# A change to a kernel

A Trainium2 kernel in raw Bass. Each change is traced through the code before it is run; then its result is given, and at the end why.

## The inputs

From the reference program:

~~~python
D_MODEL = 1024
BATCH = 1
SEQ = 512
DEPTH = 1
N_MIXERS = 4
N_SSD_LAYERS = (DEPTH + N_MIXERS - 1) // N_MIXERS
N_GLA_LAYERS = (DEPTH + N_MIXERS - 2) // N_MIXERS
N_RWKV_LAYERS = (DEPTH + N_MIXERS - 3) // N_MIXERS
N_S5_LAYERS = (DEPTH + N_MIXERS - 4) // N_MIXERS
DEEPNORM_ALPHA = (2 * DEPTH) ** 0.25
DEEPNORM_BETA = (8 * DEPTH) ** -0.25
LN_EPS = 1e-5
RMS_EPS = 1e-5
SSD_D_INNER = 2 * D_MODEL
SSD_HEAD_DIM = 64
SSD_N_HEADS = SSD_D_INNER // SSD_HEAD_DIM
SSD_N_GROUPS = 4
SSD_D_STATE = 128
SSD_CONV = 4
SSD_CHUNK = 64
SSD_CONV_DIM = SSD_D_INNER + 2 * SSD_N_GROUPS * SSD_D_STATE
SSD_IN_DIM = SSD_D_INNER + SSD_CONV_DIM + SSD_N_HEADS
GLA_N_HEADS = 4
GLA_D_K = D_MODEL // 2
GLA_D_V = D_MODEL
GLA_GATE_RANK = 16
GLA_TAU = 16.0
GLA_CHUNK = 64
GLA_IN_DIM = 2 * GLA_D_K + 2 * GLA_D_V + GLA_GATE_RANK
RWKV_HEAD_DIM = 64
RWKV_N_HEADS = D_MODEL // RWKV_HEAD_DIM
RWKV_DECAY_LORA = 64
RWKV_A_LORA = 64
RWKV_GATE_LORA = 160
RWKV_GN_EPS = 64e-5
TOP_K = 2
~~~

The reference program's inputs, by name, type and shape:

~~~text
x: float32 [1, 512, 1024]
c: float32 [1, 1024]
ada_w: float32 [1, 1024, 6144]
ada_b: float32 [1, 6144]
ln1_g: float32 [1, 1024]
ln1_b: float32 [1, 1024]
ln2_g: float32 [1, 1024]
ln2_b: float32 [1, 1024]
ssd_w_in: float32 [1, 1024, 5152]
ssd_conv_w: float32 [1, 4, 3072]
ssd_conv_b: float32 [1, 3072]
ssd_dt_bias: float32 [1, 32]
ssd_a_log: float32 [1, 32]
ssd_d: float32 [1, 32]
ssd_norm_g: float32 [1, 2048]
ssd_w_out: float32 [1, 2048, 1024]
gla_w_in: float32 [0, 1024, 3088]
gla_w_gate: float32 [0, 16, 512]
gla_b_gate: float32 [0, 512]
gla_norm_g: float32 [0, 1024]
gla_w_out: float32 [0, 1024, 1024]
rwkv_mu: float32 [0, 6, 1024]
rwkv_w_in: float32 [0, 3, 1024, 1024]
rwkv_w0: float32 [0, 1024]
rwkv_w_w1: float32 [0, 1024, 64]
rwkv_w_w2: float32 [0, 64, 1024]
rwkv_a0: float32 [0, 1024]
rwkv_w_a1: float32 [0, 1024, 64]
rwkv_w_a2: float32 [0, 64, 1024]
rwkv_w_g1: float32 [0, 1024, 160]
rwkv_w_g2: float32 [0, 160, 1024]
rwkv_k_k: float32 [0, 1024]
rwkv_k_a: float32 [0, 1024]
rwkv_r_k: float32 [0, 16, 64]
rwkv_gn_g: float32 [0, 1024]
rwkv_gn_b: float32 [0, 1024]
rwkv_w_out: float32 [0, 1024, 1024]
s5_w_in: float32 [0, 1024, 1024]
s5_a_re: float32 [0, 64, 64]
s5_a_im: float32 [0, 64, 64]
s5_log_dt: float32 [0, 64]
s5_b_re: float32 [0, 64, 64, 16]
s5_b_im: float32 [0, 64, 64, 16]
s5_c_re: float32 [0, 64, 16, 64]
s5_c_im: float32 [0, 64, 16, 64]
s5_d: float32 [0, 1024]
s5_w_glu: float32 [0, 1024, 2048]
s5_w_out: float32 [0, 1024, 1024]
moe_w_up: float32 [1, 16, 1024, 2048]
moe_w_down: float32 [1, 16, 1024, 1024]
router_w: float32 [1024, 16]
router_b: float32 [16]
~~~

## The kernel

This version passes the check below. Parts that the changes do not touch are left out, as marked.

~~~python
from contextlib import ExitStack
import numpy as np
import concourse.bass as bass
from concourse import mybir
F32 = mybir.dt.float32
F32R = mybir.dt.float32r
I32 = mybir.dt.int32
ALU = mybir.AluOpType
ACT = mybir.ActivationFunctionType
AX = mybir.AxisListType
ds = bass.ds
P = 128
D = 1024
T = 512
DC = D // P
TT = T // P
G = 4
# ... lines 18 to 27 left out
E = 16
EG = 4
ROUNDS = T // P
ALPHA = 2.0 ** 0.25
EPS = 1e-5
MU = DC + DC // 2
CONSTS = 16
RING = 4
AHEAD = 8
ROWS = 2 * T
BLOCKS = ROUNDS * E
def build(nc, x, c, ada_w, ada_b, ln1_g, ln1_b, ln2_g, ln2_b, w_in, conv_w, conv_b, dt_bias, a_log,
          d_skip, norm_g, w_out, w_up, w_down, router_w, router_b, out):
    ctx = ExitStack()
    with ctx:
        def space(stack, name, words, dtype):
            whole = stack.enter_context(nc.sbuf_tensor(name, [P, words], dtype))
            top = [0]
            def place(n, at=None):
                if at is None:
                    at = top[0]
                    top[0] += n
                assert at + n <= words, (name, at + n)
                return whole[:, at:at + n]
            place.top = top
            return place
        def sem(name):
            return ctx.enter_context(nc.semaphore(name))
        place = space(ctx, "both", 10174 + TT, F32)
# ... lines 57 to 59 left out
        before = place(P)
# ... lines 61 to 77 left out
        elast = place(HG * G * TT).rearrange("p (j n) -> p j n", j=HG)
        oacc = place(TT * D).rearrange("p (t n) -> p t n", t=TT)
# ... lines 80 to 87 left out
        nblk_i = ctx.enter_context(nc.sbuf_tensor("nblk_i", [1, 2], I32))
        h2d = nc.dram_tensor("h2d", (T, D), F32).ap()
        ydram = nc.dram_tensor("ydram", (ROWS, D), F32).ap()
        half = ExitStack()
        place = space(half, "early", 8 * D, F32)
# ... lines 93 to 98 stand in the diff
        ysplit = place(2 * 4 * T).rearrange("p (s k t) -> p s k t", s=2, k=4)
        acg = place(G * T).rearrange("p (g t) -> p g t", g=G)
        every8r = place(HG)
        place = space(half, "ssd", 23724, F32)
# ... lines 103 to 148 left out
        rows = place(2 * P, m_at + 256).rearrange("p (s n) -> p s n", s=2)
        dtv = [place(T, m_at + 512 * (i + 1)) for i in range(5)]
# ... lines 151 to 157 stand in the diff
        pieces += [hid, sgate]
        xt = place(TT * D).rearrange("p (t n) -> p t n", t=TT)
        lnr = place(2 * D).rearrange("p (a n) -> p a n", a=2)
        ring_at = place.top[0]
        ring = place(RING * 2 * D).rearrange("p (u n) -> p u n", u=RING)
        lnr2 = ring[:, 0, :].rearrange("p (a n) -> p a n", a=2)
        ytok = place(TT * D, ring_at + 2 * D).rearrange("p (t n) -> p t n", t=TT)
        x1 = oacc
        h2f = [oacc[:, t, :] for t in range(TT)]
        xg = place(D)
        yblk = place(D)
        xfull = yblk.rearrange("p (k s) -> p k s", k=DC)
# ... lines 170 to 173 left out
        tab = place(TT * (BLOCKS + 2) * 5).rearrange("p (t b c) -> p t b c", t=TT, c=5)
        wslot = place(BLOCKS + 2)
# ... lines 176 to 184 left out
        place = space(half, "moe_r", 21200, F32R)
        wr = place(RING * 4 * D).rearrange("p (u s n) -> p u s n", u=RING, s=2)
        xe = place(2 * DC * P).rearrange("p (s k t) -> p s k t", s=2, k=DC)
        hT = place(2 * DC * P).rearrange("p (s k t) -> p s k t", s=2, k=DC)
# ... lines 189 to 191 left out
        place = space(half, "moe_i", 2 * (BLOCKS + 2) + 2, I32)
        idx = place(2 * (BLOCKS + 2)).rearrange("p (b c) -> p b c", c=2)
        gix = place(1)
        six = place(1)
        half.close()
        ps = ctx.enter_context(nc.psum_tensor("ps", [P, 8, 512], F32))
        bank = lambda i: ps[:, i, :]
        bank4 = lambda i: ps[:, i, :].rearrange("p (c t) -> p c t", c=4)
        def sems(names):
            return [sem(n) for n in names.split()]
        ld_c, ld_small, ld_x, ld_wdt, ld_b0, ld_bg, ld_x2, ld_ln, ld_r, ld_out = sems("ld_c ld_small ld_x ld_wdt ld_b0 ld_bg ld_x2 ld_ln ld_r ld_out")
        s_const, s_cact, s_acc0, s_adaA, s_modp, s_accw, s_rowp, s_rowc = sems("s_const s_cact s_acc0 s_adaA s_modp s_accw s_rowp s_rowc")
        s_xtp, s_hraw, s_hinh, s_hinl, s_hinv = sems("s_xtp s_hraw s_hinh s_hinl s_hinv")
        s_dth, s_dtl, s_dtp, s_dtv, s_pre, s_prea = sems("s_dth s_dtl s_dtp s_dtv s_pre s_prea")
        s_tokp, s_tok, s_elp, s_el = sems("s_tokp s_tok s_elp s_el")
        s_uh, s_ul, s_unit = sems("s_uh s_ul s_unit")
        s_cv0, s_tap, s_cv, s_silu, s_gtap, s_zc, s_zs = sems("s_cv0 s_tap s_cv s_silu s_gtap s_zc s_zs")
        s_cb, s_cbm, s_btr, s_btok, s_xtr, s_xdt, s_xw, s_gc = sems("s_cb s_cbm s_btr s_btok s_xtr s_xdt s_xw s_gc")
        s_st, s_stu, s_stm = sems("s_st s_stu s_stm")
        s_abc, s_seg, s_dec, s_e, s_m, s_ch = sems("s_abc s_seg s_dec s_e s_m s_ch")
        s_y, s_y1, s_yz, s_sq, s_sqs, s_ms = sems("s_y s_y1 s_yz s_sq s_sqs s_ms")
        s_var, s_sqrt, s_rs, s_yh, s_yl = sems("s_var s_sqrt s_rs s_yh s_yl")
        s_out, s_oacc, s_adau, s_bc, s_bcu, s_accz = sems("s_out s_oacc s_adau s_bc s_bcu s_accz")
        s_adap, s_modt, s_rwp, s_rws, s_rwc, s_wo, s_prex, s_xfa, s_xfd, s_diag = sems("s_adap s_modt s_rwp s_rws s_rwc s_wo s_prex s_xfa s_xfd s_diag")
        s_n, s_fold, s_var1, s_sd1, s_shift, s_nrm, s_half, s_done = sems("s_n s_fold s_var1 s_sd1 s_shift s_nrm s_half s_done")
        s_h2f, s_x1p, s_xg0, s_first = sems("s_h2f s_x1p s_xg0 s_first")
# ... lines 218 to 234 stand in the diff
        ctx.enter_context(nc.allow_non_contiguous_dma("columns of a few constants"))
        block = ctx.enter_context(nc.Block())
        def groups(run, body, last):
            with run.Fori(0, G - 1) as g:
                body(g)
            last(G - 1)
# ... lines 241 to 245 left out
        def unit_x(g, i):
            return i if isinstance(g, int) and g == 0 else TU * g + (i - TU + XU + ZU)
        def unit_o(g, q, last):
# ... lines 249 to 256 stand in the diff
            adaA_v = ada_w.rearrange("l (p k) n -> p (l k) n", k=DC)
            for k in range(DC):
# ... lines 259 to 262 left out
                if k == DC - 3:
                    for t in range(TT):
                        sp.dma_start(oacc[:, t, :], x[0, t * P:(t + 1) * P, :]).then_inc(ld_x, 16)
            w_v = w_in.rearrange("l (k p) n -> p (l k) n", p=P)
            def load_tile(u, slot, col):
                if not (isinstance(u, int) and u < 2):
# ... lines 269 to 278 left out
            def mod_piece(k):
                if k == 2:
                    sp.wait_ge(s_silu, NT * G)
                elif k == 3:
                    sp.wait_ge(s_y, 4 * G)
                elif k == 4:
                    sp.wait_ge(s_ms, G)
                sp.dma_start(pieces[k], adaA_v[:, k, ds((G - 1) * D + 2 * D, D)]).then_inc(ld_adaA[k], 16)
            def last_turn():
                g = G - 1
# ... lines 289 to 306 left out
                sp.wait_ge(s_st, 3 * G)
                sp.dma_start(rw, router_w.rearrange("(k p) e -> p k e", p=P)).then_inc(ld_r, 16)
                sp.wait_ge(s_unit, unit_z(G - 1, ZU))
# ... lines 310 to 342 left out
            up_v = w_up.rearrange("l e (k p) n -> (l e) p k n", p=P)
            dn_v = w_down.rearrange("l e (k p) n -> (l e) p k n", p=P)
            def load_up(e, i):
                sp.dma_start(ring[:, i % RING, :], up_v[ds(e, 1), :, i, :].rearrange("a p n -> p (a n)")).then_inc(ld_w[i % RING], 16)
# ... lines 347 to 378 stand in the diff
            sp.wait_ge(s_wl, moe_unit(nblk, RING - 3))
            for i, row in enumerate((ln2_g, ln2_b)):
                sp.dma_start(lnr2[:, i, :], row[0:1, :].broadcast_to([P, D])).then_inc(ld_ln, 16)
            sp.wait_ge(s_first, 1)
            for t in range(TT):
                sp.dma_start(xt[:, t, :], ydram[t * P:(t + 1) * P, :]).then_inc(ld_first, 16)
            sp.wait_ge(s_wl, moe_unit(nblk, RING - 1))
            sp.wait_ge(ld_sc, 16 * nblk + 16)
            for t in range(TT):
                sp.dma_start(ytok[:, t, :], ydram[T + t * P:T + (t + 1) * P, :]).then_inc(ld_y[t], 16)
            for t in range(TT):
                sp.wait_ge(s_done, t + 1)
                sp.dma_start(out[0, t * P:(t + 1) * P, :], xt[:, t, :]).then_inc(ld_out, 16)
            sp.wait_ge(ld_out, 16 * TT)
        @block.gpsimd
        def _(pool):
# ... lines 395 to 405 left out
            sel_of(gmask, ALU.is_ge, 0, [[-HG, G]], 1).then_inc(s_const, 1)
# ... lines 407 to 409 left out
            pool.affine_select(out=gmask, in_=gmask, compare_op=ALU.is_ge, fill=0.0, base=HG - 1,
                               pattern=[[HG, G]], channel_multiplier=-1).then_inc(s_const, 1)
# ... lines 412 to 418 left out
            def unit_low(u, slot, to=None):
                to = wsplit[:, slot] if to is None else to
                pool.wait_ge(s_uh, u + 1)
                pool.tensor_tensor(to[:, 1, :], stage[:, slot, :], to[:, 0, :].bitcast(F32), ALU.subtract).then_inc(s_ul, 1)
            pool.wait_ge(s_dth, 1)
            pool.tensor_tensor(dtsplit[1], wdt, dtsplit[0].bitcast(F32), ALU.subtract).then_inc(s_dtl, 1)
            for k in range(0, DC, 2):
                pool.wait_ge(s_hinh, k + 1)
                pool.tensor_tensor(hin[:, 1, k, :], hraw[:, k % 4, :], hin[:, 0, k, :].bitcast(F32), ALU.subtract).then_inc(s_hinl, 1)
# ... lines 428 to 432 left out
            pool.memset(oacc, 0.0)
# ... lines 434 to 452 left out
            pool.dma_start(rb, router_b.rearrange("(a e) -> a e", a=1).broadcast_to([P, E])).then_inc(ld_sc, 16)
            pool.memset(tab[:, :, BLOCKS:, :], 0.0).then_inc(s_tab, 1)
            pool.memset(xg, 0.0).then_inc(s_xg0, 1)
            pool.wait_ge(s_xg0, 1)
            def gather(n):
                pool.wait_ge(s_idx, n + 1)
# ... lines 459 to 461 left out
                pool.sem_inc(s_ready, 1)
                pool.indirect_dma_start(xg, None, h2d, bass.IndirectOffsetOnAxis(ap=gix, axis=0),
                                        bounds_check=T - 1, oob_is_err=False).then_inc(ld_g, 16)
            def select(n):
# ... lines 466 to 468 left out
                pool.sem_inc(s_ready, 1)
# ... lines 470 to 472 left out
            def widen(n, count):
                cols = (slice(None), slice(None), ds(n * (D // E), D // E))
                row = lambda a: lnr[:, a:a + 1, ds(n * (D // E), D // E)].broadcast_to([P, TT, D // E])
                pool.tensor_tensor(x1[cols], xt[cols], row(0), ALU.mult).then_inc(s_x1p, 1)
                pool.wait_ge(s_x1p, 2 * count + 1)
                pool.tensor_tensor(x1[cols], x1[cols], row(1), ALU.add).then_inc(s_x1p, 1)
            def scatter(n, rows):
                pool.wait_ge(ld_sc, 16 * n + 16)
                pool.tensor_copy(six, idx[:, ds(n, 1), 1]).then_inc(s_six, 1)
                pool.wait_ge(s_ye, n + 2)
                pool.wait_ge(s_six, n + 1)
                pool.sem_inc(s_ready, 1)
                pool.indirect_dma_start(ydram, bass.IndirectOffsetOnAxis(ap=six, axis=0), rows, None,
                                        bounds_check=ROWS - 1, oob_is_err=False).then_inc(ld_sc, 16)
            pool.wait_ge(s_xgt, 2)
            select(1)
            pool.wait_ge(ld_h2, 16 * TT)
# ... lines 490 to 497 left out
            final = pool.value_load(nblk_i[0:1, 1:2], min_val=E - 1, max_val=BLOCKS - 1)
# ... lines 499 to 505 left out
            pool.wait_ge(s_x1p, 2 * final + 2)
            pool.wait_ge(ld_sc, 16 * final + 16)
            pool.sem_inc(s_first, 1)
            scatter(final, ylast)
        @block.scalar
        def _(act):
            act.sem_inc(s_e, 1)
# ... lines 513 to 523 left out
            def unit_high(u, slot, nth):
# ... lines 525 to 527 left out
                act.activation(wsplit[:, slot, 0, :], stage[:, slot, :], ACT.Identity).then_inc(s_uh, 1)
            act.wait_ge(ld_wdt, 16)
            act.activation(dtsplit[0], wdt, ACT.Identity).then_inc(s_dth, 1)
            act.wait_ge(ld_small, 16 * 8)
            act.activation(aneg[0:32, :], aneg[0:32, :], ACT.Exp).then_inc(s_prea, 1)
            for k in range(DC):
                act.wait_ge(s_hraw, k + 1)
                act.activation(hin[:, 0, k, :], hraw[:, k % 4, :], ACT.Identity).then_inc(s_hinh, 1)
# ... lines 536 to 538 left out
            act.activation(dtv[0][0:32], ps[0:32, 3, :], ACT.Identity, bias=dtb[0:32]).then_inc(s_prea, 1)
# ... lines 540 to 557 left out
            def zcopy(g, i):
                act.wait_ge(s_unit, unit_z(g, i) + 1)
                act.activation(yT[:, i, :], bank(i % 2), ACT.Identity).then_inc(s_zc, 1)
            def exps(g, h):
# ... lines 562 to 565 left out
                act.activation(ebc[:, h % 2, :], bank(2 + h % 2), ACT.Exp).then_inc(s_e, 1)
# ... lines 567 to 571 left out
            def turn(g, last):
                turn_unit(g, 1)
                act.wait_ge(s_btr, g + 1)
                act.activation(btok, bank4(5), ACT.Identity).then_inc(s_btok, 1)
                act.wait_ge(s_yl, 4 * g + 1)
# ... lines 577 to 607 left out
                for q in range(4):
                    act.activation(ysplit[:, 0, q, :], yT[:, q, :], ACT.Identity, scale=gnd[:, 0, q:q + 1]).then_inc(s_yh, 1)
# ... lines 610 to 617 left out
                if last:
                    act.wait_ge(s_abc, HG * G)
                    for i in (6, 7):
                        act.wait_ge(ld_u[i % 2], 16 * (TU // 2 * g + (XU // 2 + i // 2 + 1)))
                        act.activation(wlate[i - 6][:, 0, :], stage[:, i % 2, :], ACT.Identity).then_inc(s_uh, 1)
# ... lines 623 to 652 left out
            def half_rows(h):
                act.wait_ge(s_h2t, h + 1)
                if h >= 4:
                    act.wait_ge(s_lg, h - 3)
                act.activation(preT[h % 4], bank4(turn_bank(h)), ACT.Identity).then_inc(s_h2tc, 1)
# ... lines 658 to 660 left out
            def fold_diagonals():
                act.wait_ge(s_rwp, 1)
                act.wait_ge(s_yz, 4 * G)
                act.wait_ge(s_y, 4 * G)
                for a, col in enumerate((rowa, rowb)):
                    for k in range(DC):
                        op = act.activation(diag[a][:, k, :], ident, ACT.Identity, scale=col[:, k:k + 1])
                    op.then_inc(s_diag, 1)
            def fold_copy(i):
                act.wait_ge(s_rws, 2 + i)
                n = i % 2
                act.activation(modr[:, 2 - i // 2, n * 512:(n + 1) * 512], bank(fold_bank[i]), ACT.Identity).then_inc(s_fold, 1)
            def normalise(t):
# ... lines 674 to 687 stand in the diff
            deviation(0)
            normalise(0)
# ... lines 690 to 698 left out
            def rows_high(n, j):
                act.wait_ge(s_xgt, 2 * n + j + 1)
                act.activation(xe[:, 0, 4 * j:4 * j + 4, :], bank4(4 + j), ACT.Identity).then_inc(s_xeh, 1)
# ... lines 702 to 765 stand in the diff
                act.activation(rstd[:, t:t + 1], mv[:, t, 1:2], ACT.Sqrt, bias=epsc).then_inc(s_sd1, 1)
        @block.vector
        def _(dve):
            for s in (s_oacc, s_var, s_stu, s_adau, s_yl, s_bcu, s_ye):
                dve.sem_inc(s, 1)
# ... lines 771 to 787 left out
            def hin_low(k):
                dve.wait_ge(s_hinh, k + 1)
                dve.tensor_tensor(hin[:, 1, k, :], hraw[:, k % 4, :], hin[:, 0, k, :].bitcast(F32), ALU.subtract).then_inc(s_hinv, 1)
            for k in range(DC):
# ... lines 792 to 795 left out
                dve.tensor_scalar(hraw[:, k % 4, :], bank(x_bank(k)), modcol(DC + k), modcol(k),
# ... lines 797 to 836 left out
            def state_step(g, k):
                dve.wait_ge(s_st, 3 * g + k + 1)
                if k == 0:
                    dve.tensor_copy(state[:, 0, :], bank(5)).then_inc(s_stu, 1)
                else:
# ... lines 842 to 845 left out
                    dve.tensor_tensor(state[:, k, :], stmp, bank(5), ALU.add).then_inc(s_stu, 1)
# ... lines 847 to 866 left out
            def centre_weights():
                dve.wait_ge(s_rws, 1)
                link(dve.tensor_reduce(sums2, ps[:, 5, 0:2 * DC * E].rearrange("p (a k e) -> p a e k", a=2, k=DC), AX.X, ALU.add))
                dve.scalar_tensor_tensor(rwc, sums2[:, 0, :].unsqueeze(1).broadcast_to([P, DC, E]), -1.0 / D, rwpb[:, 0], ALU.mult, ALU.add).then_inc(s_rwc, 1)
            def residual(n, t):
                cols = slice(n * 512, (n + 1) * 512)
# ... lines 873 to 875 left out
                dve.scalar_tensor_tensor(o, bank(wo_bank(i)), rstd4[:, t:t + 1], o, ALU.mult, ALU.add).then_inc(s_oacc, 1)
                dve.wait_ge(s_oacc, 8 * (G - 1) + i + 2)
# ... lines 878 to 883 left out
            def skip(g, q):
# ... lines 885 to 888 left out
                dve.scalar_tensor_tensor(yt, xT[:, q, :], gnd[:, 1, q:q + 1], bank(6 + q % 2), ALU.mult, ALU.add).then_inc(s_y1, 1)
# ... lines 890 to 894 left out
            def turn(g, last):
# ... lines 896 to 935 left out
                for q in range(4):
                    dve.wait_ge(s_yh, 4 * g + q + 1)
                    dve.scalar_tensor_tensor(ysplit[:, 1, q, :], yT[:, q, :], gnd[:, 0, q:q + 1], ysplit[:, 0, q, :].bitcast(F32), ALU.mult, ALU.subtract).then_inc(s_yl, 1)
# ... lines 939 to 984 left out
            step(dve.tensor_tensor(cv, ev, cv, ALU.subtract))
# ... lines 986 to 1000 left out
            step(dve.tensor_tensor(ev.rearrange("p (c t) -> p c t", t=P), acum3[:, :, P - 1:P].broadcast_to([32, TT, P]), acum3, ALU.subtract))
            xbc_tile(0, 1)
            for g in range(G):
                dve.tensor_scalar(acg[0:32, g, :], stk[0:32], gmask[0:32, g:g + 1], None, ALU.mult).then_inc(s_dtv, 1)
            dve.wait_ge(s_dtv, 2 + G)
            for g in range(G):
                dve.scalar_tensor_tensor(acg[32:64, g, :], stk[0:32], gmask[0:32, g:g + 1], acg[0:32, g, :].bitcast(F32), ALU.mult, ALU.subtract).then_inc(s_dtv, 1)
            dve.tensor_reduce(every8, ident.rearrange("p (a j) -> p j a", j=HG), AX.X, ALU.add).then_inc(s_dtv, 1)
            dve.wait_ge(s_dtv, 3 + 2 * G)
# ... lines 1010 to 1024 left out
                dve.scalar_tensor_tensor(shift[:, t:t + 1], mv[:, t, 0:1], -1.0, rstd[:, t:t + 1], ALU.mult, ALU.mult).then_inc(s_shift, 1)
            def modulate(t):
                dve.wait_ge(s_nrm, t + 1)
# ... lines 1028 to 1038 stand in the diff
            residual(1, 2)
            scale(1)
            residual(1, 3)
            scale(2)
            scale(3)
            dve.wait_ge(s_lg, 2 * TT)
            dve.wait_ge(ld_sc, 16)
# ... lines 1046 to 1049 left out
            dve.tensor_tensor(prob, prob, b3(red), ALU.subtract).then_inc(s_mx, 1)
# ... lines 1051 to 1101 left out
            link(dve.tensor_tensor(tab[:, :, 0:E, 3], wts, whi.bitcast(F32), ALU.subtract))
            dve.tensor_copy(tabc[:, :, 0:5], tab[:, :, 0, :]).then_inc(s_tabc, 1)
            def slots(n):
                dve.wait_ge(s_idxp, n + 1)
                b = 6 if isinstance(n, int) and n == 0 else 4
                dve.tensor_scalar(idx[:, ds(n, 1), :].rearrange("p a c -> p (a c)"), ps[:, b, 0:2], float(ROWS), None, ALU.add)
                dve.tensor_scalar(wslot[:, ds(n, 1)], ps[:, b, 2:3], ps[:, b, 3:4], None, ALU.add).then_inc(s_idx, 1)
            link(dve.tensor_reduce(nbf[:, 0:1], ps[:, 7, TT * E:TT * E + E], AX.X, ALU.max))
            link(dve.tensor_scalar(cnt[:, 0:1], nbf[:, 0:1], float(P), float(E), ALU.is_gt, ALU.mult))
            link(dve.tensor_scalar(cnt[:, 1:2], nbf[:, 0:1], float(2 * P), float(E), ALU.is_gt, ALU.mult))
            link(dve.tensor_scalar(cnt[:, 2:3], nbf[:, 0:1], float(3 * P), float(E), ALU.is_gt, ALU.mult))
            link(dve.tensor_reduce(nbf[:, 1:2], cnt[:, 0:3], AX.X, ALU.add))
# ... lines 1114 to 1123 stand in the diff
                dve.tensor_tensor(xe[:, 1, h, :], bank4(4 + j), xe[:, 0, h, :].bitcast(F32), ALU.subtract).then_inc(s_xel, 1)
# ... lines 1125 to 1130 stand in the diff
                h = slice(4 * j, 4 * j + 4)
                dve.tensor_tensor(to[:, 1, h, :], bank4(4 + j), to[:, 0, h, :].bitcast(F32), ALU.subtract).then_inc(s_hTl, 1)
            def evacuate(n, u, to, first_bank):
                dve.wait_ge(s_wu, u)
# ... lines 1135 to 1188 stand in the diff
                op = dve.tensor_scalar(tab[:, :, these, 4], pm, float(-1 - P * r), None, ALU.add)
            op.then_inc(s_tab, 1)
# ... lines 1191 to 1198 stand in the diff
            for t in range(TT):
                dve.tensor_tensor(x1[:, t, :], x1[:, t, :], xt[:, t, :], ALU.add).then_inc(s_half, 1)
# ... lines 1201 to 1207 left out
            def finish(t):
                dve.wait_ge(s_var1, TT + t + 1)
                link(dve.scalar_tensor_tensor(xt[:, t, :], xt[:, t, :], mv[:, t, 0:1], lnr2[:, 0, :], ALU.subtract, ALU.mult))
# ... lines 1211 to 1220 left out
        def _(pe):
            mm = nc.tensor.matmul
            pe.wait_ge(s_const, CONSTS)
            def x_chunk(k):
                for t in range(TT):
                    op = nc.tensor.transpose(ps[:, x_bank(k), t * P:(t + 1) * P], oacc[:, t, k * P:(k + 1) * P], ident)
# ... lines 1227 to 1230 left out
            mm(ps[:, 0, 192:208], halves[0:2, :], dsrow[0:2, :], start=True, stop=True).then_inc(s_rowp, 1)
# ... lines 1232 to 1236 left out
            for k in range(DC):
                for j in (DC + k, k):
                    op = mm(ps[:, mod_bank(k), 160 + j:161 + j], accA[:, j * P:(j + 1) * P], ones[:, 0:1], start=True, stop=True)
# ... lines 1240 to 1278 left out
            pe.wait_ge(s_dtv, 4 + 2 * G)
# ... lines 1280 to 1296 left out
            def state_sum(g, k):
# ... lines 1298 to 1302 left out
                mm(bank(5), btok[:, k, :], xw[:, k, :], start=True, stop=True).then_inc(s_st, 1)
# ... lines 1304 to 1319 left out
            def mod_piece(k):
# ... lines 1321 to 1323 left out
                op.then_inc(s_adap, 1)
            def project(n, t):
                i = n * TT + t
                if i == 0:
                    pe.wait_ge(s_zc, ZT * G)
                elif i == 2:
                    pe.wait_ge(s_var, G + 1)
                elif i >= 3:
                    pe.wait_ge(s_oacc, 8 * (G - 1) + 1 + i - 2)
                for kk in range(2):
                    if t == 0:
                        pe.wait_ge(s_ul, unit_o(G - 1, 2 * n + kk, True) + 1)
# ... lines 1336 to 1352 left out
            def half_logits(h):
# ... lines 1354 to 1359 left out
                op.then_inc(s_lg, 1)
            def fold_row(i):
                if i == 3:
                    pe.wait_ge(s_fold, 1)
                else:
                    pe.wait_ge(s_oacc, 8 * (G - 1) + 1 + (7, 6, 8)[i])
                pe.wait_ge(s_diag, i // 2 + 1)
                n = i % 2
                mm(bank(fold_bank[i]), ones, diag[i // 2][:, 4 * n:4 * n + 4, :].rearrange("p k n -> p (k n)"), start=True, stop=True).then_inc(s_rws, 1)
            def last_projection():
                pe.wait_ge(s_bcu, 2 * (G - 1) + 1)
# ... lines 1371 to 1375 left out
                pe.wait_ge(s_e, HG * G + 1)
                for k in range(3):
                    mod_piece(k)
            def last_tiles():
# ... lines 1380 to 1382 left out
                mm(ps[:, 5, 0:2 * DC * E], ones, rwpb.rearrange("p a k e -> p (a k e)"), start=True, stop=True).then_inc(s_rws, 1)
# ... lines 1384 to 1409 left out
            def turn(g, last):
# ... lines 1411 to 1448 left out
                if not last:
                    pe.wait_ge(s_adau, DC * g + DC + 1)
                    pe.wait_ge(s_e, HG * g + HG + 1)
                    for n in range(2):
                        mm(bank(2 + n), ones, acc[:, n * 512:(n + 1) * 512], start=True, stop=True).then_inc(s_bc, 1)
# ... lines 1454 to 1469 left out
                pe.wait_ge(s_yl, 4 * g + 5)
                if last:
                    last_tiles()
                for q in range(0 if last else OU):
                    pe.wait_ge(s_ul, unit_o(g, q, last) + 1)
                    wh, wl = parts(q % 2, 4, 256)
                    for j in range(2):
                        if q:
                            pe.wait_ge(s_oacc, 8 * g + 2 * q + j)
                        for t in (2 * j, 2 * j + 1):
                            to, tt = ps[:, 6 + j, (t % 2) * 256:(t % 2 + 1) * 256], slice(t * P, (t + 1) * P)
                            for k in range(4):
                                mm(to, ysplit[:, 0, k, tt], wh[:, k, :], start=(k == 0), stop=False)
                                mm(to, ysplit[:, 0, k, tt], wl[:, k, :], start=False, stop=False)
                                op = mm(to, ysplit[:, 1, k, tt], wh[:, k, :], start=False, stop=(k == 3))
# ... lines 1485 to 1491 left out
            mm(ps[:, 7, 0:(TT + 1) * E], ones, cum.rearrange("p t e -> p (t e)"), start=True, stop=False)
            mm(ps[:, 7, 0:TT * E], before, mask.rearrange("p t e -> p (t e)"), start=False, stop=True).then_inc(s_pos, 1)
            mod_piece(DC - 1)
            pe.wait_ge(ld_bg, 16 * G)
            for n in range(2):
                mm(bank(2 + n), ones, acc[:, n * 512:(n + 1) * 512], start=False, stop=True).then_inc(s_bc, 1)
            def slot_rows(n):
                pe.wait_ge(s_sel, n + 1)
                for t in range(TT):
                    op = mm(ps[:, 6 if isinstance(n, int) and n == 0 else 4, 0:4], sel[:, t, :], tabc[:, t, 0:4], start=(t == 0), stop=(t == TT - 1))
                op.then_inc(s_idxp, 1)
            def turn_rows(n):
                pe.wait_ge(ld_g, 16 * n)
                pe.wait_ge(s_idx, n + 2)
                for j in range(2):
                    for k in range(4):
                        d = 4 * j + k
                        op = nc.tensor.transpose(ps[:, 4 + j, k * P:(k + 1) * P], xg[:, d * P:(d + 1) * P], ident)
                    op.then_inc(s_xgt, 1)
            def turn_hidden(n):
                for j in range(2):
                    pe.wait_ge(s_hid, 2 * n + j + 3)
                    for k in range(4):
                        d = 4 * j + k
                        op = nc.tensor.transpose(ps[:, 4 + j, k * P:(k + 1) * P], hid[:, d * P:(d + 1) * P], ident)
                    op.then_inc(s_hp, 1)
            def products(to, xh, xl, wh, wl, start, stop):
                n = range(len(to))
                for i in n:
                    mm(to[i], xh, wh[i], start=start, stop=False)
                for i in n:
                    mm(to[i], xh, wl[i], start=False, stop=False)
                for i in n:
                    op = mm(to[i], xl, wh[i], start=False, stop=stop)
                return op
            def down(u, j, first_bank, rows):
                slot = j % RING
                pe.wait_ge(s_wl, u + 1)
                for kk in range(2):
                    k = 2 * j + kk
# ... lines 1532 to 1573 stand in the diff
            pe.wait_ge(s_nrm, TT)
            for j in range(2):
                for k in range(4):
                    d = 4 * j + k
                    for t in range(TT):
                        op = mm(ps[:, 4 + j, k * P:(k + 1) * P], xt[:, t, d * P:(d + 1) * P], sel[:, t, :].bitcast(F32), start=(t == 0), stop=(t == TT - 1))
                op.then_inc(s_xgt, 1)
            pe.wait_ge(s_tabc, 1)
# ... lines 1582 to 1593 stand in the diff
NAMES = ["x", "c", "ada_w", "ada_b", "ln1_g", "ln1_b", "ln2_g", "ln2_b", "ssd_w_in", "ssd_conv_w", "ssd_conv_b",
         "ssd_dt_bias", "ssd_a_log", "ssd_d", "ssd_norm_g", "ssd_w_out", "moe_w_up", "moe_w_down", "router_w", "router_b"]
# ... lines 1596 to 1608 left out
~~~

## The check

Each version is built for the chip and then run in the instruction-level simulator with its race detector on. The run must end, and the outputs must be finite and agree with the reference within bounds. A version can fail by a data race, a semaphore race, a deadlock, NaN or inf, wrong values, a read of memory that it has not written, or a refusal by the build. The simulator fills memory that was never written with NaN and refuses most reads of bytes that still belong to an earlier tile.

## Change 1, to the kernel above

~~~diff
--- before.py
+++ after.py
@@ -93,6 +93,11 @@
         early = place(8 * D).rearrange("p (s n) -> p s n", s=4)
         half.close()
         half = ExitStack()
+        space(half, "below", 20488, F32)
+        place = space(half, "raw", 2 * DC * D, F32)
+        raw = place(2 * DC * D).rearrange("p (i n) -> p i n", i=DC)
+        half.close()
+        half = ExitStack()
         place = space(half, "ssd_r", 2 * DC * T + 4 * D + 2 * 4 * T + G * T + HG, F32R)
         hin = place(2 * DC * T).rearrange("p (s k t) -> p s k t", s=2, k=DC)
         wsplit = place(4 * D).rearrange("p (u s n) -> p u s n", u=2, s=2)
@@ -151,7 +156,7 @@
         stk = place(T, m_at + 512 * 6)
         half.close()
         half = ExitStack()
-        place = space(half, "moe", 20480, F32)
+        place = space(half, "moe", 20488, F32)
         hid = place(D)
         sgate = place(D)
         ylast = sgate
@@ -218,17 +223,17 @@
         s_h2t, s_h2tc, s_lg, s_mx, s_ex, s_mask, s_pos, s_nblk = sems("s_h2t s_h2tc s_lg s_mx s_ex s_mask s_pos s_nblk")
         s_wh, s_wl, s_wu = sems("s_wh s_wl s_wu")
         s_tab, s_tabc, s_sel, s_idxp, s_idx, s_gix, s_six, s_ready = sems("s_tab s_tabc s_sel s_idxp s_idx s_gix s_six s_ready")
-        ld_h2, ld_g, ld_sc, ld_first = sems("ld_h2 ld_g ld_sc ld_first")
+        s_gate0, ld_h2, ld_g, ld_sc, ld_first = sems("s_gate0 ld_h2 ld_g ld_sc ld_first")
         s_xgt, s_xeh, s_xel, s_gate, s_hid, s_hp, s_hTh, s_hTl, s_ye = sems("s_xgt s_xeh s_xel s_gate s_hid s_hp s_hTh s_hTl s_ye")
         ld_adaA = [sem(f"ld_adaA{i}") for i in range(DC)]
         ld_ada = [sem(f"ld_ada{i}") for i in range(2)]
         ld_u = [sem(f"ld_u{i}") for i in range(2)]
         ld_y = [sem(f"ld_y{i}") for i in range(TT)]
         ld_w = [sem(f"ld_w{i}") for i in range(RING)]
+        ld_raw = [sem(f"ld_raw{i}") for i in range(2)]
         x_bank = lambda k: 1 + k % 6
         mod_bank = lambda k: 0 if k < 4 else 7
         fold_bank = (0, 4, 1, 0)
-        PLAIN = (2, 3)
         wo_bank = lambda i: (0, 1, 4)[i % 3]
         turn_bank = lambda h: 6 + h % 2
         x_banks = (0, 6, 7, 1)
@@ -249,8 +254,8 @@
             return TU * g + (XU + ZU + (0 if last else XU) + q)
         def moe_unit(b, i, first=False):
             return AHEAD + i if first else MU * b + (AHEAD + i - 4)
-        def moe_loads(b, i, first=False):
-            return 16 * (i // RING + 1) if first else 16 * (MU // RING) * b + 16 * (i // RING)
+        def moe_loads(b, i):
+            return 16 * (MU // RING) * b + 16 * (i // RING)
         @block.sync
         def _(sp):
             sp.dma_start(ccol, c.rearrange("a (p k) -> p (a k)", k=DC)).then_inc(ld_c, 16)
@@ -347,32 +352,50 @@
             def load_down(e, j):
                 sp.dma_start(ring[:, j % RING, :].rearrange("p (k n) -> p k n", k=2),
                              dn_v[ds(e, 1), :, 2 * j:2 * j + 2, :].rearrange("a p k n -> p (a k) n")).then_inc(ld_w[j % RING], 16)
+            def load_raw(i):
+                sp.dma_start(raw[:, i, :], up_v[0, :, i, :]).then_inc(ld_raw[i // 4], 16)
+            for i in range(RING):
+                sp.sem_inc(ld_w[i], 32)
+            sp.wait_ge(s_yl, 4 * G + 1)
+            sp.wait_ge(s_adap, 3)
+            for i in range(4):
+                load_raw(i)
             sp.wait_ge(s_wo, TT)
-            load_up(0, 0)
-            load_up(0, 1)
+            load_up(1, 0)
+            load_up(1, 1)
             sp.wait_ge(s_wo, 2 * TT)
             mod_piece(DC - 2)
             mod_piece(DC - 1)
-            load_up(0, 2)
-            load_up(0, 3)
-            for i in range(RING, DC):
-                if i == RING + 2:
-                    for t in range(TT):
-                        sp.wait_ge(s_h2f, t + 1)
-                        sp.dma_start(h2d[t * P:(t + 1) * P, :], oacc[:, t, :]).then_inc(ld_h2, 16)
-                sp.wait_ge(s_wu if i - RING in PLAIN else s_wl, moe_unit(0, i, True) - RING + 1)
-                load_up(0, i)
+            load_up(1, 2)
+            load_up(1, 3)
+            sp.wait_ge(s_lg, 2 * TT)
+            sp.wait_ge(s_rws, 5)
+            sp.wait_ge(s_adap, DC - 1)
+            for i in range(4, DC):
+                load_raw(i)
+            for t in range(TT):
+                sp.wait_ge(s_h2f, t + 1)
+                sp.dma_start(h2d[t * P:(t + 1) * P, :], oacc[:, t, :]).then_inc(ld_h2, 16)
             sp.wait_ge(s_nblk, 1)
             nblk = sp.value_load(nblk_i[0:1, 0:1], min_val=E, max_val=BLOCKS)
-            with sp.Fori(1, nblk) as b:
-                up_e = sp.snap(b % E)
-                dn_e = sp.snap((b + (E - 1)) % E)
-                for i in range(MU):
+            final = sp.value_load(nblk_i[0:1, 1:2], min_val=E - 1, max_val=BLOCKS - 1)
+            def load_rest(b, up_e, dn_e):
+                for i in range(RING, MU):
                     sp.wait_ge(s_wl, moe_unit(b, i) - RING + 1)
                     if i < DC:
                         load_up(up_e, i)
                     else:
                         load_down(dn_e, i - DC)
+            with sp.Fori(1, final) as b:
+                load_rest(b, sp.snap(b % E), sp.snap((b + (E - 1)) % E))
+                up_n = sp.snap((b + 1) % E)
+                for i in range(RING):
+                    sp.wait_ge(s_wl, moe_unit(b, MU + i) - RING + 1)
+                    load_up(up_n, i)
+            load_rest(final, E - 1, E - 2)
+            for j in range(RING):
+                sp.wait_ge(s_wl, moe_unit(nblk, j) - RING + 1)
+                load_down(E - 1, j)
             for j in range(RING):
                 sp.wait_ge(s_wl, moe_unit(nblk, j) - RING + 1)
                 load_down(E - 1, j)
@@ -674,14 +697,16 @@
                 act.wait_ge(s_shift, t + 1)
                 act.wait_ge(s_h2t, TT + t + 1)
                 act.activation(xt[:, t, :], xt[:, t, :], ACT.Identity, bias=shift[:, t:t + 1], scale=rstd[:, t:t + 1]).then_inc(s_nrm, 1)
-            def high(b, i, first=False):
-                u = moe_unit(b, i, first)
-                act.wait_ge(ld_w[i % RING], moe_loads(b, i, first))
-                if not (first and i < RING):
-                    act.wait_ge(s_wu, u - RING + 1)
+            def high(b, i):
+                act.wait_ge(ld_w[i % RING], moe_loads(b, i))
+                if isinstance(b, int):
+                    act.wait_ge(s_wu, AHEAD + 2 * (i + 1))
+                else:
+                    act.wait_ge(s_wu, moe_unit(b, i) - RING + 1)
                 act.activation(wr[:, i % RING, 0, :], ring[:, i % RING, :], ACT.Identity).then_inc(s_wh, 1)
-            act.sem_inc(s_wh, AHEAD)
+            act.sem_inc(s_wh, AHEAD + DC)
             act.sem_inc(s_hTh, 2)
+            act.sem_inc(s_xeh, 2)
             fold_diagonals()
             for h in range(TT + 1):
                 half_rows(h)
@@ -702,64 +727,59 @@
             def hidden_high(n, j, to):
                 act.wait_ge(s_hp, 2 * n + j + 3)
                 act.activation(to[:, 0, 4 * j:4 * j + 4, :], bank4(4 + j), ACT.Identity).then_inc(s_hTh, 1)
-            def gates(b, u):
-                act.wait_ge(s_wu, u)
+            def gates(b):
+                if isinstance(b, int):
+                    act.wait_ge(s_gate0, 1)
+                else:
+                    act.wait_ge(s_wu, moe_unit(b, DC))
                 for j in range(2):
                     act.activation(sgate[:, j * 512:(j + 1) * 512], bank(j), ACT.Silu).then_inc(s_gate, 1)
-            def moe(b, first, last):
-                for i in range(4 if first else 3, 6):
-                    high(b, i, first)
-                if not first:
-                    hidden_high(b - 1, 0, hT)
-                    hidden_high(b - 1, 1, hT)
-                high(b, 6, first)
-                high(b, 7, first)
-                if not first:
-                    for i in range(DC, MU - 1):
-                        high(b, i)
-                if first:
-                    for i in range(3):
-                        high(b + 1, i)
-                gates(b, moe_unit(b, DC, first))
+            def moe_first():
+                high(1, 0)
+                high(1, 1)
+                gates(0)
+                rows_high(1, 0)
+                rows_high(1, 1)
+                high(1, 2)
+            def moe(b, last):
+                for i in range(3, 6):
+                    high(b, i)
+                hidden_high(b - 1, 0, hT)
+                hidden_high(b - 1, 1, hT)
+                high(b, 6)
+                high(b, 7)
+                for i in range(DC, MU - 1):
+                    high(b, i)
+                gates(b)
                 if not last:
                     rows_high(b + 1, 0)
                     rows_high(b + 1, 1)
-                if not first:
-                    high(b, MU - 1)
+                high(b, MU - 1)
                 if last:
                     hidden_high(b, 0, xe)
                     hidden_high(b, 1, xe)
-                if not first:
-                    for i in range(3):
-                        high(b + 1, i)
+                for i in range(3):
+                    high(b + 1, i)
             act.wait_ge(s_mx, 1)
             act.activation(prob, prob, ACT.Exp).then_inc(s_ex, 1)
             normalise(2)
             normalise(3)
-            high(0, 0, True)
-            high(0, 1, True)
             fold_copy(2)
             fold_copy(3)
-            act.wait_ge(s_wh, AHEAD + 2)
-            act.sem_inc(s_wh, len(PLAIN))
             act.wait_ge(s_nrm, TT)
             act.activation(rstd, rstd, ACT.Silu)
             act.wait_ge(s_xgt, 1)
             for k in range(4):
                 op = act.activation(xfull[:, k, :], ps[:, 4, k * P:(k + 1) * P], ACT.Identity, bias=rowb[:, k:k + 1], scale=rowa[:, k:k + 1])
             op.then_inc(s_xfa, 1)
-            act.wait_ge(s_xfa, 1)
-            act.activation(xe[:, 0, 0:4, :], xfull[:, 0:4, :], ACT.Identity).then_inc(s_xeh, 1)
-            act.wait_ge(s_xfd, 1)
-            act.activation(xe[:, 0, 4:8, :], xfull[:, 4:8, :], ACT.Identity).then_inc(s_xeh, 1)
             act.wait_ge(s_fold, 4)
             act.activation(lnr, lnr, ACT.Identity, scale=ALPHA).then_inc(s_fold, 1)
-            moe(0, True, False)
+            moe_first()
             act.wait_ge(s_nblk, 1)
             final = act.value_load(nblk_i[0:1, 1:2], min_val=E - 1, max_val=BLOCKS - 1)
             with act.Fori(1, final) as b:
-                moe(b, False, False)
-            moe(final, False, True)
+                moe(b, False)
+            moe(final, True)
             high(final + 1, 3)
             for t in range(TT):
                 act.wait_ge(s_var1, TT + t + 1)
@@ -1028,11 +1048,12 @@
                 dve.wait_ge(s_fold, 4)
                 link(dve.tensor_tensor(h2f[t], xt[:, t, :], modr[:, 2, :], ALU.mult))
                 dve.tensor_tensor(h2f[t], h2f[t], modr[:, 1, :], ALU.add).then_inc(s_h2f, 1)
-            def low(b, i, first=False):
-                dve.wait_ge(s_wh, moe_unit(b, i, first) + 1)
+            def low(b, i):
+                dve.wait_ge(s_wh, moe_unit(b, i) + 1)
                 dve.tensor_tensor(wr[:, i % RING, 1, :], ring[:, i % RING, :], wr[:, i % RING, 0, :].bitcast(F32), ALU.subtract).then_inc(s_wl, 1)
-            dve.sem_inc(s_wl, AHEAD)
+            dve.sem_inc(s_wl, AHEAD + DC)
             dve.sem_inc(s_hid, 2)
+            dve.sem_inc(s_xel, 2)
             residual(1, 0)
             residual(1, 1)
             scale(0)
@@ -1114,10 +1135,6 @@
             dve.tensor_scalar(nblk_i[0:1, 0:1], nbf[0:1, 1:2], float(E), None, ALU.add)
             dve.tensor_scalar(nblk_i[0:1, 1:2], nbf[0:1, 1:2], float(E - 1), None, ALU.add).then_inc(s_nblk, 1)
             gate_row(G - 1)
-            low(0, 0, True)
-            low(0, 1, True)
-            dve.wait_ge(s_wl, AHEAD + 2)
-            dve.sem_inc(s_wl, len(PLAIN))
             def rows_low(n, j):
                 dve.wait_ge(s_xeh, 2 * n + j + 1)
                 h = slice(4 * j, 4 * j + 4)
@@ -1125,6 +1142,8 @@
             def hidden(b, j):
                 half = slice(j * 512, (j + 1) * 512)
                 dve.wait_ge(s_gate, 2 * b + j + 1)
+                if isinstance(b, int):
+                    dve.wait_ge(s_wu, AHEAD + DC)
                 dve.tensor_tensor(hid[:, half], sgate[:, half], bank(2 + j), ALU.mult).then_inc(s_hid, 1)
             def hidden_low(n, j, to):
                 dve.wait_ge(s_hTh, 2 * n + j + 3)
@@ -1135,54 +1154,50 @@
                 two = lambda a: a.rearrange("p (n f) -> p n f", n=2)
                 dve.scalar_tensor_tensor(two(to), ps[:, first_bank:first_bank + 2, :], wslot[:, ds(n, 1)], two(modr[:, 3, :]),
                                          ALU.mult, ALU.mult).then_inc(s_ye, 1)
-            def moe(b, first, last):
-                for i in range(4 if first else 3, 6):
-                    low(b, i, first)
-                if first:
-                    slots(1)
-                if not first:
-                    hidden_low(b - 1, 0, hT)
-                    hidden_low(b - 1, 1, hT)
-                low(b, 6, first)
-                low(b, 7, first)
-                if not first:
-                    low(b, DC)
+            def moe_first():
+                slots(0)
+                slots(1)
+                low(1, 0)
+                slots(2)
+                low(1, 1)
+                rows_low(1, 0)
+                rows_low(1, 1)
+                hidden(0, 0)
+                hidden(0, 1)
+                low(1, 2)
+            def moe(b, last):
+                for i in range(3, 6):
+                    low(b, i)
+                hidden_low(b - 1, 0, hT)
+                hidden_low(b - 1, 1, hT)
+                low(b, 6)
+                low(b, 7)
+                low(b, DC)
                 if not last:
                     slots(b + 2)
-                if not first:
-                    low(b, DC + 1)
-                    low(b, DC + 2)
-                if first:
-                    for i in range(3):
-                        low(b + 1, i)
+                low(b, DC + 1)
+                low(b, DC + 2)
                 hidden(b, 0)
                 hidden(b, 1)
                 if not last:
                     rows_low(b + 1, 0)
                     rows_low(b + 1, 1)
-                if not first:
-                    low(b, MU - 1)
+                low(b, MU - 1)
                 if last:
                     hidden_low(b, 0, xe)
                     hidden_low(b, 1, xe)
-                if not first:
-                    for i in range(3):
-                        low(b + 1, i)
-                    dve.wait_ge(ld_sc, 16 * (b - 1) + 16)
-                    evacuate(b - 1, moe_unit(b, MU), yblk, 6)
-            dve.wait_ge(s_xeh, 1)
-            dve.tensor_tensor(xe[:, 1, 0:4, :], xfull[:, 0:4, :], xe[:, 0, 0:4, :].bitcast(F32), ALU.subtract).then_inc(s_xel, 1)
+                for i in range(3):
+                    low(b + 1, i)
+                dve.wait_ge(ld_sc, 16 * (b - 1) + 16)
+                evacuate(b - 1, moe_unit(b, MU), yblk, 6)
+            for t in range(TT):
+                modulate(t)
             dve.wait_ge(s_xgt, 2)
             for k in range(4, DC):
                 op = dve.tensor_scalar(xfull[:, k, :], ps[:, 5, (k - 4) * P:(k - 3) * P], rowa[:, k:k + 1], rowb[:, k:k + 1], ALU.mult, ALU.add)
             op.then_inc(s_xfd, 1)
-            dve.wait_ge(s_xeh, 2)
-            dve.tensor_tensor(xe[:, 1, 4:8, :], xfull[:, 4:8, :], xe[:, 0, 4:8, :].bitcast(F32), ALU.subtract).then_inc(s_xel, 1)
-            for t in range(TT):
-                modulate(t)
-            slots(0)
             dve.wait_ge(s_bcu, 2 * G + 1)
-            moe(0, True, False)
+            moe_first()
             for r in range(1, ROUNDS):
                 these = slice(r * E, (r + 1) * E)
                 dve.tensor_copy(tab[:, :, these, 0:4], tab[:, :, 0:E, 0:4])
@@ -1191,8 +1206,8 @@
             dve.wait_ge(s_nblk, 1)
             final = dve.value_load(nblk_i[0:1, 1:2], min_val=E - 1, max_val=BLOCKS - 1)
             with dve.Fori(1, final) as b:
-                moe(b, False, False)
-            moe(final, False, True)
+                moe(b, False)
+            moe(final, True)
             low(final + 1, 3)
             evacuate(final, moe_unit(final + 1, RING), ylast, 0)
             dve.wait_ge(ld_first, 16 * TT)
@@ -1532,42 +1547,56 @@
                     cols = [[wr[:, slot, s, kk * D + n * 512:kk * D + (n + 1) * 512] for n in range(2)] for s in range(2)]
                     op = products([bank(first_bank), bank(first_bank + 1)], rows[:, 0, k, :], rows[:, 1, k, :], cols[0], cols[1], k == 0, k == DC - 1)
                 op.then_inc(s_wu, 1)
-            def moe(b, first, last):
+            def raw_unit(i, banks):
+                for n in banks:
+                    op = mm(bank(n), xfull[:, i, :], raw[:, i, n * 512:(n + 1) * 512], start=(i == 0), stop=(i == DC - 1))
+                return op
+            def moe_first():
+                pe.wait_ge(s_xfa, 1)
+                pe.wait_ge(ld_raw[0], 16 * 4)
+                for i in range(4):
+                    raw_unit(i, range(4)).then_inc(s_wu, 1)
+                    if i == 1:
+                        slot_rows(1)
+                pe.wait_ge(s_xfd, 1)
+                pe.wait_ge(ld_raw[1], 16 * 4)
+                for i in range(4, DC):
+                    op = raw_unit(i, range(2))
+                    if i == 5:
+                        pe.wait_ge(s_idx, 2)
+                        slot_rows(2)
+                op.then_inc(s_gate0, 1)
+                turn_rows(1)
+                for i in range(4, DC):
+                    raw_unit(i, range(2, 4)).then_inc(s_wu, 1)
+            def moe(b, last):
                 for i in range(DC):
                     if i % 4 == 0:
                         pe.wait_ge(s_xel, 2 * b + i // 4 + 1)
-                    if i == 0 and not first:
+                    pe.wait_ge(s_wl, moe_unit(b, i) + 1)
+                    cols = [[wr[:, i % RING, s, n * 512:(n + 1) * 512] for n in range(4)] for s in range(2)]
+                    x = [xe[:, s, i, :] for s in range(2)]
+                    if i == 0:
+                        pe.wait_ge(s_gate, 2 * b)
+                        products([bank(n) for n in range(2)], x[0], x[1], cols[0][0:2], cols[1][0:2], True, False)
                         pe.wait_ge(s_hid, 2 * b + 2)
-                    if first and i in PLAIN:
-                        pe.wait_ge(ld_w[i % RING], moe_loads(b, i, first))
-                        for n in range(4):
-                            op = mm(bank(n), xfull[:, i, :], ring[:, i % RING, n * 512:(n + 1) * 512], start=False, stop=False)
-                        op.then_inc(s_wu, 1)
-                        continue
-                    pe.wait_ge(s_wl, moe_unit(b, i, first) + 1)
-                    cols = [[wr[:, i % RING, s, n * 512:(n + 1) * 512] for n in range(4)] for s in range(2)]
-                    products([bank(n) for n in range(4)], xe[:, 0, i, :], xe[:, 1, i, :], cols[0], cols[1], i == 0, i == DC - 1).then_inc(s_wu, 1)
-                    if i == 1 and not first:
+                        products([bank(n) for n in range(2, 4)], x[0], x[1], cols[0][2:4], cols[1][2:4], True, False).then_inc(s_wu, 1)
+                    else:
+                        products([bank(n) for n in range(4)], x[0], x[1], cols[0], cols[1], False, i == DC - 1).then_inc(s_wu, 1)
+                    if i == 1:
                         pe.wait_ge(s_xel, 2 * b + 2)
                         turn_hidden(b - 1)
-                    if first and i == 4:
-                        pe.wait_ge(s_xel, 2)
-                        slot_rows(1)
-                    if first and i == 6:
-                        pe.wait_ge(s_idx, 2)
-                        slot_rows(2)
-                    if i == 4 and not first and not last:
+                    if i == 4 and not last:
                         pe.wait_ge(s_hTl, 2 * b)
                         slot_rows(b + 2)
                 if not last:
                     turn_rows(b + 1)
-                if not first:
-                    pe.wait_ge(s_hTl, 2 * b)
-                    pe.wait_ge(s_ye, b)
-                    for j in range(4):
-                        down(moe_unit(b, DC + j), j, 6, hT)
-                        if last and j == 1:
-                            turn_hidden(b)
+                pe.wait_ge(s_hTl, 2 * b)
+                pe.wait_ge(s_ye, b)
+                for j in range(4):
+                    down(moe_unit(b, DC + j), j, 6, hT)
+                    if last and j == 1:
+                        turn_hidden(b)
             pe.sem_inc(s_wu, AHEAD)
             pe.sem_inc(s_hp, 2)
             pe.wait_ge(s_sel, 1)
@@ -1582,12 +1611,12 @@
             slot_rows(0)
             pe.wait_ge(s_bcu, 2 * G + 1)
             pe.wait_ge(s_fold, 4)
-            moe(0, True, False)
+            moe_first()
             pe.wait_ge(s_nblk, 1)
             final = pe.value_load(nblk_i[0:1, 1:2], min_val=E - 1, max_val=BLOCKS - 1)
             with pe.Fori(1, final) as b:
-                moe(b, False, False)
-            moe(final, False, True)
+                moe(b, False)
+            moe(final, True)
             pe.wait_ge(s_hTl, 2 * final + 2)
             for j in range(4):
                 down(moe_unit(final + 1, j), j, 0, xe)
~~~

### Trace

1. The diff, in order.
- Allocation: `raw`, 16384 F32 words, sits 20488 words above the half's base. "moe" grows to 20488.
- Semaphores: `s_gate0` and `ld_raw[0..1]` are new, `PLAIN` goes, and `moe_loads` loses `first`.
- Sync queue: expert 0's up weights go into `raw`. The ring is primed with expert 1. The loop is split into `load_rest` and a prefetch of the next block, then `load_rest(final, ...)`, then a down loop.
- Scalar: `high`, `gates` and `moe_first` change, as do the initial increments of `s_wh` and `s_xeh`; block 0 rounding goes.
- Vector: the same pattern with `low`, `hidden`, `moe_first` and `slots(0)`. `modulate` moves ahead of the second half of `xfull`.
- Tensor: `raw_unit` and `moe_first`. `moe` now takes banks 0-1 before it waits for banks 2-3.

2. Where does `raw` lie? "moe_r" starts at the same 20488 words, and `wr` is its first 4·4·1024 = 16384 words, so `raw` covers `wr` exactly. Each `wr` slot of 4096 words covers two `raw` chunks: slot 0 over 0,1; slot 1 over 2,3; slot 2 over 4,5; slot 3 over 6,7.
Space: 10178 + 20488 + 21200 + 134 = 52000 words, below the ssd phase's 10178 + 18440 + 23724 = 52342. The maximum is unchanged.

3. Can `high(1, i)` overwrite `raw` while the PE reads it? The wait is `s_wu >= AHEAD + 2 * (i + 1)`: 10, 12, 14 for i = 0, 1, 2.
The PE starts at 8 and increments once for each of `raw` 0..3 over four banks, giving 12. It then increments for each second pass of 4..7, giving 16. At 10 chunks 0,1 are finished; at 12, chunks 2,3; at 14, both passes of 4,5.
In the runtime loop `high(1, 3)` waits for `moe_unit(1,3) - 3` = 12+8+3-4-3 = 16, which means all chunks. `low` follows `s_wh`, hence the same order. This closes.

4. Do the counts start right? `moe_unit(1,0)` = 16, and `s_wh` and `s_wl` both start at AHEAD + DC = 16. `low(1,0)` waits for 17, which `high(1,0)` gives.
`s_xeh` and `s_xel` start at 2; `rows_low(1,0)` waits for 3 and `moe(1)` for `s_xel` 3 and 4. `s_hid` starts at 2, block 0 adds 2, and `moe(1)` waits for 4. `s_gate` is 2 after `gates(0)`, as asked. These agree.

5. Are the PSUM banks of the first block safe? Gate banks 0,1 end with `s_gate0`, and only then does `gates(0)` read them while the PE writes banks 2,3 and 4,5.
`hidden(0, j)` reads bank 2+j after `s_wu` 16, the last write. `moe(1)` refills 0,1 after `s_gate` 2 and 2,3 after `s_hid` 4.
Bank 4 is read for `xfull` before `s_xfa`, which the PE awaits ahead of `slot_rows(1)`. `slot_rows(2)` waits for `s_idx` 2, and `turn_rows(1)` for `s_idx` 3. Bank 5 is read before `s_xfd`, which the PE awaits. No collision shows.

6. Is there a cycle in the new start? The DVE order is `slots(0)`, `slots(1)`, `low(1,0)`, `slots(2)`. `low(1,0)` needs `high(1,0)`, which needs `s_wu` 10, which comes from the first two chunks. `slot_rows(1)` follows the second.
`turn_rows(1)` needs `slots(2)`, whose product the PE has already issued. No cycle in these lines.
`xfull` is `yblk`; `evacuate(0, ...)` writes it only after `s_wu` reaches `moe_unit(1, MU)`, past every `raw_unit`.
Chunks 0..3 of `raw` are loaded after `s_yl` 4G+1 and `s_adap` 3. Which ssd tiles lie beneath them is left out, so nothing is concluded there.

7. The ring counts. Each `ld_w` starts at 32 and expert 1's load adds 16, giving 48. `moe_loads(1, 0..3)` = 48, `(1, 4..7)` = 64, `(1, 8..11)` = 80.
`load_rest(1)` adds two loads per slot, giving 80, and the prefetch for block 2 one more, giving 96 = `moe_loads(2, 0)`. In general, ahead of the final block's rest the count is 48·final, and after it 48·final + 32.
With nblk = final + 1, the closing down loop adds 16 and gives 48·nblk, exactly what `high(final + 1, j)` awaits. One closing loop is enough.

8. How many closing loops are there? The hunk adds `load_rest(final, E - 1, E - 2)` and then `for j in range(RING):` with `load_down(E - 1, j)`. The unchanged context after it is the same three lines again. The old version had that loop once, directly after its `Fori`.
The header's 50 new lines agree with both being present. So `ring[:, 0..3]` is loaded twice with expert 15's down weights.

9. Does anything order the second set? Its wait is `s_wl >= moe_unit(nblk, j) - RING + 1`, the same number the first set already passed.
Take final = 15, nblk = 16, so `moe_unit(16, j)` = 196 + j. The first loop waits for 193, 194, 195, 196. The second waits for 193..196 again, all met at once.
Unit 196, slot 0 of the closing downs, is read by `high` only afterwards and makes `s_wl` 197. At the second issue for slot 0 the queue knows only 196. The first DMA into slot 0 has not been awaited on `ld_w[0]` by the sync engine, nor have its consumers been awaited.
The Trainium skill's DMA page says that two DMAs on one queue are not ordered and that a dependent one must wait for the first one's semaphore. Both write the same bytes of `ring[:, 0, :]`, so this is a write-after-write race.

10. What else meets the second set? `high(16, 0)` on ACT reads `ring[:, 0, :]` once `ld_w[0]` reaches 768, and `low(16, 0)` reads it next. The second DMA may be writing then; equal bytes do not make it ordered.
Later `lnr2`, which is ring slot 0, is loaded after `s_wl` reaches `moe_unit(nblk, 1)` = 197, with no wait for the second load's completion. A late duplicate could put weights over ln2's rows. `ytok`, over slots 1 and 2, is exposed in the same way.
The wait at 768 on `ld_w[0]` can also be met by a mix of increments of the two loads, a semaphore race on the same spot.

11. Weighing. The first block, the PSUM order and the counts through the last rest are consistent. The duplicated closing loop is certain on every schedule: the second DMA's write to slot 0 has no ordering with the first DMA's write or with its readers. The ambiguous wait on `ld_w` comes from the same lines, but the unordered write to the ring exists already when the second DMA is issued. The forecast is a data race on `ring`, with a semaphore race as the nearest alternative label.

Verdict before the run: it fails with a data race (chance of passing: 4 in 100).

### Result

The version failed with a data race.

~~~text
RaceCondition: Single-core race (core 0)
WRITE(moe) without proper synchronization with prior op READ(moe) which is Activation instruction #575, but this WRITE is only synchronized with Activation instructions through #572. The current op is SDMA packets on HWDGE queue of SP (qSPDynamicHW) engines 0,1,2,3,4,5,6,7,8,9,10,11,12,13,14,15 (#309 on engine 0).
Prior Instruction I-1740 : ACT Activation wait:S[s_wu]>=R[Activation_tmp_1737] out=[dt.float32r@moe_r_set:[[21200, 128], [1, 2048]]] in=[dt.float32@moe_set+8192:[[20488, 128], [1, 2048]], 0, 1, 0] func=ActivationFunctionType.Identity  update:S[s_wh]++1
Current Instruction I-531 :  SP DMACopy wait:S[s_wl]>=R[SP_tmp_514] out=[dt.float32@moe_set+8192:[[20488, 128], [1024, 2], [1, 1024]]] in=[dt.float32@in_moe_w_down_set+15728640:[[1024, 128], [131072, 2], [1, 1024]]] queue=qSPDynamicHW mode=Copy oob_is_err=True cce_op=AluOpType.bypass single_packet=False ant_dge_precooked=True  update:S[ld_w0]+=16
~~~

## Trying a fix

Steps 8 to 10 found it. I-531 is the repeated `load_down(E - 1, 0)`, writing ring slot 0 (moe+8192); I-1740, Activation #575, is `high(final + 1, 0)` reading it. SP's waits cover Activation only through #572, `high(final, MU - 1)`. One closing loop must go.

~~~diff
--- before.py
+++ after.py
@@ -397,7 +397,4 @@
                 sp.wait_ge(s_wl, moe_unit(nblk, j) - RING + 1)
                 load_down(E - 1, j)
-            for j in range(RING):
-                sp.wait_ge(s_wl, moe_unit(nblk, j) - RING + 1)
-                load_down(E - 1, j)
             sp.wait_ge(s_wl, moe_unit(nblk, RING - 3))
             for i, row in enumerate((ln2_g, ln2_b)):
~~~

One closing loop leaves each `ld_w` at 48·nblk, the count `high(final + 1, j)` awaits, and each load follows the last `low` of its slot. `lnr2` and `ytok` again follow the last reads of slots 0, 1 and 2. No space or other count changes. The run had reached the closing block, so most of the new start is already exercised; the small risk is a fault in the tail or in the values. Chance of passing: 93 in 100.

The patched version passed the check.

The run confirms that one closing loop suffices and that no further race, wrong value or deadlock lay behind the repeated one; the patched version was not run on a chip. The patch cures the fault by removing the second write to each ring slot. It adds no order and gives up no overlap and no part of the change.

## Why change 1 failed

The rule is in the code: a ring slot may be refilled only after its last reader has signalled. For slot 0 the repeated wait asks for s_wl at 12·nblk + 1, where 12·nblk + 5 would be needed. Before the change a single loop stood there, and that same wait covers `high(final, 8)` and `low(final, 8)`, the readers of the slot's previous load.

A chip could be harmed (not run). The duplicate bytes equal the first, but the Trainium skill's DMA page says that two in-flight DMAs sharing a semaphore can meet a wait before data has landed. A late duplicate may also cover `lnr2` or `ytok`.

The trace in hindsight. The forecast was right. Steps 8 and 9 decided it: the loop stands twice, and its waits 193 to 196 are already met. Step 10 named the reader, `high(16, 0)`, that the message pairs with the write; step 9 led with the write against the first DMA's write, which this message does not print. Step 9 says that `high` reads unit 196 only after the second issue, but nothing orders it so: `high(16, 0)` waits for `ld_w[0]` at 768 and `s_wu` at 193, not for `s_wl` at 196, and in the message it is the prior operation. The race holds in either order. Recounted, these hold: 12·16 + 4 = 196, 48·16 = 768, and 197 for the `lnr2` wait. The second fault, mixed increments on `ld_w[0]`, is absent from the patched version, since one closing load per slot remains. Its pass supports the simulator view of steps 3 to 6; step 6 left the ssd tiles beneath `raw` open because their lines are not printed.

To carry over. When a load loop is restructured around a ring, read the unchanged lines after the hunk too, and check for each refill that the waits ahead of it cover the latest reader of that slot; repeating a wait that is already met proves nothing new.
